# A change to a kernel

A Trainium2 kernel in raw Bass for eight cores. Each change is traced through the code before it is run; then its result is given, and at the end why.

## The inputs

From the reference program:

~~~python
D_MODEL = 1024
BATCH = 16
SEQ = 2048
DEPTH = 1
HEAD_DIM = 64
HEADS_PER_GROUP = 4
ATTN_GROUPS = ((128, 1), (512, 4), (2048, 16))
N_ATTN_HEADS = HEADS_PER_GROUP * len(ATTN_GROUPS)
ATTN_OUT_W = HEADS_PER_GROUP * HEAD_DIM
ROPE_DIM = HEAD_DIM // 4
ROPE_THETA = 500000.0
BLOCK = 128
SSM_CH_PER_GROUP = 16
SSM_GROUPS = 32
SSM_W = SSM_CH_PER_GROUP * SSM_GROUPS
SSM_STATE = 64
D_FF = -(-8 * D_MODEL // (3 * 256)) * 256
QKV_W = 3 * N_ATTN_HEADS * HEAD_DIM
GATE_W = 2 * D_MODEL
IN_W = QKV_W + SSM_W + GATE_W
RMS_EPS = 1e-6
NEG_INF = -1e30
def setup_inputs(seed: int = 0) -> dict:
    key = jax.random.key(seed)
    ks = jax.random.split(key, 24)
    f32 = jnp.float32
    nrm = lambda k, shape, scale: jax.random.normal(k, shape, f32) * scale
    x = jax.random.normal(ks[0], (BATCH, SEQ, D_MODEL), f32)
    norm_mix_g = 1.0 + nrm(ks[1], (DEPTH, D_MODEL), 0.05)
    w_in = nrm(ks[2], (DEPTH, D_MODEL, IN_W), D_MODEL ** -0.5)
    n_idx = jnp.arange(SSM_STATE, dtype=f32)
    ssm_a_re = -0.5 * jnp.exp(nrm(ks[3], (DEPTH, SSM_GROUPS, SSM_STATE), 0.05))
    ssm_a_im = math.pi * n_idx + nrm(ks[4], (DEPTH, SSM_GROUPS, SSM_STATE), 0.01)
    ssm_log_dt = jax.random.uniform(ks[5], (DEPTH, SSM_GROUPS), f32, math.log(1e-3), math.log(1e-1))
    ssm_b_re = nrm(ks[6], (DEPTH, SSM_GROUPS, SSM_STATE, SSM_CH_PER_GROUP), (2.0 * SSM_CH_PER_GROUP) ** -0.5)
    ssm_b_im = nrm(ks[7], (DEPTH, SSM_GROUPS, SSM_STATE, SSM_CH_PER_GROUP), (2.0 * SSM_CH_PER_GROUP) ** -0.5)
    ssm_c_re = nrm(ks[8], (DEPTH, SSM_GROUPS, SSM_CH_PER_GROUP, SSM_STATE), SSM_STATE ** -0.5)
    ssm_c_im = nrm(ks[9], (DEPTH, SSM_GROUPS, SSM_CH_PER_GROUP, SSM_STATE), SSM_STATE ** -0.5)
    ssm_d = nrm(ks[10], (DEPTH, SSM_GROUPS, SSM_CH_PER_GROUP), 1.0)
    w_glu = nrm(ks[11], (DEPTH, SSM_W, 2 * D_MODEL), SSM_W ** -0.5)
    w_attn_out = nrm(ks[12], (DEPTH, ATTN_OUT_W, D_MODEL), ATTN_OUT_W ** -0.5)
    w_out = nrm(ks[13], (DEPTH, D_MODEL, D_MODEL), D_MODEL ** -0.5)
    norm_ffn_g = 1.0 + nrm(ks[14], (DEPTH, D_MODEL), 0.05)
    w_ffn_gate = nrm(ks[15], (DEPTH, D_MODEL, D_FF), D_MODEL ** -0.5)
    w_ffn_up = nrm(ks[16], (DEPTH, D_MODEL, D_FF), D_MODEL ** -0.5)
    w_ffn_down = nrm(ks[17], (DEPTH, D_FF, D_MODEL), D_FF ** -0.5)
    norm_final_g = 1.0 + nrm(ks[18], (D_MODEL,), 0.05)
    return {"x": x, "norm_mix_g": norm_mix_g, "w_in": w_in,
            "ssm_a_re": ssm_a_re, "ssm_a_im": ssm_a_im, "ssm_log_dt": ssm_log_dt,
            "ssm_b_re": ssm_b_re, "ssm_b_im": ssm_b_im, "ssm_c_re": ssm_c_re,
            "ssm_c_im": ssm_c_im, "ssm_d": ssm_d, "w_glu": w_glu,
            "w_attn_out": w_attn_out, "w_out": w_out, "norm_ffn_g": norm_ffn_g,
            "w_ffn_gate": w_ffn_gate, "w_ffn_up": w_ffn_up, "w_ffn_down": w_ffn_down,
            "norm_final_g": norm_final_g}
~~~

## The kernel

This version passes the check below. Parts that the changes do not touch are left out, as marked.

~~~python
import math
from contextlib import ExitStack
import numpy as np
import ml_dtypes
import concourse.bass as bass
import concourse.mybir as mybir
from concourse.bass_utils import run_bass_kernel_spmd
F32 = mybir.dt.float32
BF16 = mybir.dt.bfloat16
AF = mybir.ActivationFunctionType
ALU = mybir.AluOpType
NCORES = 8
S = 2048
D = 1024
NSEQ = 2
DFF = 2816
NFC = DFF // 128
GROUPS = ((128, 1), (512, 4), (2048, 16))
MAGIC = 12582912.0
L = 16
NJ = L + 1
MAT_W = 5120
MAT_M3, MAT_M4, MAT_A, MAT_B = 1536, 2560, 3584, 4096
# ... lines 24 to 30 stand in the diff
class Signals:
    def __init__(self, nc, stack):
        self.nc, self.stack, self.made = nc, stack, {}
    def __getitem__(self, name):
        if name not in self.made:
            self.made[name] = self.stack.enter_context(self.nc.semaphore(name))
        return self.made[name]
def build_program():
    nc = bass.Bass("TRN2", target_bir_lowering=False)
    def din(name, shape, dt=F32):
        return nc.dram_tensor(name, list(shape), dt, kind="ExternalInput").ap()
    x = din("x", [NSEQ * S, D])
    wqkv = din("wqkv", [3, 128, 8 * 768])
    wu = din("wu", [128, 8 * 512])
    wdp = din("wdp", [4, 128, 26 * 256])
    wout = din("wout", [128, 8 * D])
    wgu = din("wgu", [11, 128, 16 * 256])
    wfd = din("wfd", [DFF, D])
    gains = din("gains", [3, D])
    s_lam = din("s_lam", [128, 96])
    s_b = din("s_b", [128, 2 * 512])
    s_c = din("s_c", [128, 2 * 512])
    s_d = din("s_d", [128, 128])
    c_cst = din("c_cst", [128, 8 + NJ])
    c_mrow = din("c_mrow", [128, 128])
    c_ident = din("c_ident", [128, 128], BF16)
    c_smask = din("c_smask", [128, 512], BF16)
    c_ropec = din("c_ropec", [128, 768])
    c_ropes = din("c_ropes", [128, 768])
    out = nc.dram_tensor("out", [NSEQ * S, D], F32, kind="ExternalOutput").ap()
# ... lines 61 to 65 left out
    with ExitStack() as top:
        top.enter_context(nc.allow_non_contiguous_dma(reason="strided token rows"))
        sg = Signals(nc, top)
# ... lines 69 to 73 left out
        identb = sb(top, "identb", [128, 128], BF16)
# ... lines 75 to 80 left out
        gain_at = -(-nc.sbuf_base // 32) * 32
        gain0 = sb(top, "gain0", [128, D], F32)
        r16 = sb(top, "r16", [128, 32], F32)
        ph = sb(top, "ph", [128, 32], F32)
        def small(name):
            return [sb(top, f"{name}{i}", [128, 1], F32) for i in range(2)]
        ss, rs = small("ss"), small("rs")
        fss, frs, oss, ors = small("fss"), small("frs"), small("oss"), small("ors")
        Z0 = -(-nc.sbuf_base // 1024) * 1024
        def at(name, kb, cols, dt=BF16):
            return nc.alloc_sbuf_tensor_at(name, [128, cols], dt, offset=Z0 + int(kb * 1024))
        h_fm = at("h_fm", 139, 8 * S)
        yact_fm = at("yact_fm", 171, 4 * S)
        attn_fm = at("attn_fm", 187, 2 * S)
        H3 = h_fm[:].rearrange("p (k t) -> p k t", k=8)
        AT3 = attn_fm[:].rearrange("p (j t) -> p j t", j=2)
        YA3 = yact_fm[:].rearrange("p (k t) -> p k t", k=4)
        xst = [at(f"xst{i}", kb, D, F32) for i, kb in enumerate((78, 82, 130, 134))]
        htm = [at(f"htm{i}", 86 + 2 * i, D) for i in range(2)]
        junk = at("junk", 90, D)
        wqs = [at(f"wg{i}", kb, 8 * 768) for i, kb in enumerate((92, 0))]
        W3s = [wqs[i][:].rearrange("p (k c) -> p k c", k=8) for i in (0, 1, 0)]
        vaug = [at(f"vaug{i}", 26 + 0.53125 * i, 260) for i in range(6)]
        qktm = [at(f"qktm{i}", 29.25 + i, 512) for i in range(3)]
        qkT = [at(f"qkT{i}", 32.25 + i, 512) for i in range(3)]
        prob = [at(f"prob{i}", 35.25 + 2 * i, 1024) for i in range(2)]
        probT = [at(f"probT{i}", 39.25 + 2 * i, 1024) for i in range(2)]
        ob = [at(f"ob{i}", 43.25 + 1.0625 * i, 264, F32) for i in range(4)]
        q8 = [at(f"q8{i}", 47.5 + 0.5 * i, 128, F32) for i in range(3)]
        rp = [[at(f"rp{i}_{k}", 49 + 0.5 * (2 * i + k), 128, F32) for k in range(2)] for i in range(3)]
# ... lines 111 to 117 stand in the diff
        den = at("den", 60.75, 4, F32)
        s_bs = at("s_bs", 68, 1024, F32)
        t5 = at("t5", 72, 512, F32)
        t6 = at("t6", 74, 512, F32)
        lam = at("lam", 76.5, 96, F32)
        dts, lrdt, tht, w1, w2, w3, nr, fre, fms = (at(n_, 76.875 + 0.125 * i, 32, F32)
                                                    for i, n_ in enumerate(("dts", "lrdt", "tht", "w1", "w2", "w3", "nr", "fre", "fms")))
        s_cs = at("s_cs", 104, 1024, F32)
        BX = at("BX", 108, 528, F32)
        BYs = at("BYs", 110.125, 512, F32)
        PR, PI, PRs, PIs, MAG, ANG, KT = (at(n_, 112.25 + 2.125 * i, NJ * 32, F32)
                                              for i, n_ in enumerate(("PR", "PI", "PRs", "PIs", "MAG", "ANG", "KT")))
        tq = at("tq", 120.75, 1024, F32)
        tr = at("tr", 124.75, 1024, F32)
        mrow = at("mrow", 138, 128, F32)
        s_ds = at("s_ds", 138.5, 128, F32)
        E = at("E", 12, 4 * NJ * 16, F32)
        te = at("te", 16.25, 4 * NJ * 16, F32)
        Qb = at("Qb", 20.5, 1024)
        KB = at("KB", 22.5, 256)
        MOa = [at(f"MOa{i}", kb, 1536) for i, kb in enumerate((187, 192))]
        MOb = [at(f"MOb{i}", kb, 1024) for i, kb in enumerate((190, 23))]
        tang = at("tang", 77, 2048, F32)
        tkk = at("tkk", 130, 2048, F32)
        wus = [at(f"wus{q_}", kb, 8 * 512) for q_, kb in enumerate((171, 77))]
        Y = at("Y", 61, 8192)
        U = at("U", 171, 8192)
        P1 = [at(f"P1{i}", 13 + i, 512) for i in range(2)]
        P2 = [at(f"P2{i}", 15 + i, 512) for i in range(2)]
        tab = [[at(f"tab{j}{k}", 17 + 4 * j + 2 * k, 512, F32) for k in range(2)] for j in range(2)]
        m1, m2, zz = (at(n_, 85 + 2 * i, 512, F32) for i, n_ in enumerate(("m1", "m2", "zz")))
        matg = [at(f"matg{i}", 117 + 3 * i, MAT_M3) for i in range(2)]
        maty = [at(f"maty{i}", 123 + 7 * i, MAT_W - MAT_M3) for i in range(2)]
        dpw = [at(f"dpw{i}", kb, 26 * 256) for i, kb in enumerate((104, 0, 117, 13))]
# ... lines 152 to 160 left out
        WGUt = [at(f"wgu{i}", kb, 16 * 256)
                for i, kb in enumerate((130, 104, 0, 117, 13, 139, 147, 155, 163, 171, 179))]
# ... lines 163 to 173 left out
        xr = [at(f"xr{i}", kb, D, F32) for i, kb in enumerate((72, 100))]
# ... lines 175 to 182 left out
        jv = cst[:, 8:8 + NJ].unsqueeze(2).to_broadcast([128, NJ, 32])
        def bc_j(t):
            return t[:].unsqueeze(1).to_broadcast([128, NJ, 32])
        def g16(ap):
            return ap.rearrange("p (g c) -> p g c", g=32)
        def bc16(ap):
            return ap.unsqueeze(2).to_broadcast([128, 32, 16])
        def powers(t, o, n):
            return t[:, 0:n * 32].rearrange("p (j g) -> p g j", g=32)[:, 4 * o:4 * o + 4, :].unsqueeze(3).to_broadcast([128, 4, n, 16])
        def chans(ap, o, n):
            return ap[:, 64 * o:64 * o + 64].rearrange("p (g c) -> p g c", g=4).unsqueeze(2).to_broadcast([128, 4, n, 16])
        def rope_part(t, gi, n):
            return t[:, gi * 256:(gi + n) * 256]
        def sp_setup_in(e):
# ... lines 197 to 199 left out
            e.dma_start(out=identb[:], in_=c_ident).then_inc(sg["ident_in"], 16)
# ... lines 201 to 279 left out
        def dve_table_step(e, ch, k):
            gs = slice(ch * 16, ch * 16 + 16)
            tv = tang[:].rearrange("p (g m) -> p g m", g=16)
            if k == 0:
# ... lines 284 to 287 left out
                e.tensor_tensor(out=tv, in0=ph[:, gs].unsqueeze(2).to_broadcast([128, 16, 128]),
                                in1=mrow[:].unsqueeze(1).to_broadcast([128, 16, 128]), op=ALU.mult).then_inc(sg["s_tstep"], 1)
# ... lines 290 to 338 left out
        def pe_mats_turn(e, o):
# ... lines 340 to 343 left out
            for i in range(8):
                ins = e.transpose(bfv(banks[6])[:, i * 128:(i + 1) * 128], Qb[:, i * 128:(i + 1) * 128], identb[:])
# ... lines 346 to 353 left out
        def act_mats_turn(e, o):
# ... lines 355 to 359 left out
            e.activation(out=m0[:, :, 0:128], in_=src, func=AF.Copy)
            e.activation(out=m0[:, :, 128:192], in_=src[:, :, 0:64], func=AF.Copy).then_inc(sg["s_m01"], 1)
        def act_mats_k(e, o):
# ... lines 363 to 365 left out
            e.activation(out=MOb[o % 2][:].rearrange("p (g n) -> p g n", g=4),
                         in_=E[:].rearrange("p (g n) -> p g n", g=4)[:, :, 16:272], func=AF.Copy).then_inc(sg["s_m3"], 1)
# ... lines 368 to 370 left out
            e.activation(out=KB[:, 16:256], in_=banks[6][:, 16:256], func=AF.Copy).then_inc(sg["s_kact"], 1)
# ... lines 372 to 401 left out
        for o_, s_ in enumerate(SETUP):
# ... lines 403 to 405 left out
        TURN_AT = {s_ + 3: o_ for o_, s_ in enumerate(SETUP)}
        K_AT = {s_ + 4: o_ for o_, s_ in enumerate(SETUP)}
        KDVE_AT = {s_ + 5: o_ for o_, s_ in enumerate(SETUP)}
        OUT_AT = {s_ + 4 - (o_ == 7): o_ for o_, s_ in enumerate(SETUP)}
        TOEP_AT = {s_ + 5 - (o_ == 7): o_ for o_, s_ in enumerate(SETUP)}
# ... lines 411 to 438 left out
        def pe_a(e, n):
# ... lines 440 to 442 left out
            for kc in range(8):
                ins = e.transpose(bfv(a_bank(n))[:, kc * 128:(kc + 1) * 128], htm[n % 2][:, kc * 128:(kc + 1) * 128], identb[:])
# ... lines 445 to 452 left out
        bAT = bfv(bPT).rearrange("p (h two i) -> p h two i", h=4, two=2)[:, :, 0, :]
        G1, G2 = 16, 32
        def tokv(ix, ap3):
            gi, dil, r_, n_, blk = BLOCKS[ix]
            return ap3.rearrange("p k (n i d) -> p k d n i", d=dil, i=128)[:, :, r_, n_, :]
        def fused(q, ix):
            return q == 1 or ix >= 16
        def att_rows(q, g, ix):
            gi, dil, r_, n_, blk = BLOCKS[ix]
            return att[g, q * S:(q + 1) * S, :].rearrange("(n i d) c -> d n i c", d=dil, i=128)[r_, n_]
        def heads(ap):
            return ap.rearrange("p (h e) -> p h e", h=4)
        def of_par(ap, par):
            return ap.rearrange("p (j par) -> p par j", par=2)[:, par, :]
# ... lines 467 to 469 left out
        for q_, first in enumerate((30, 26)):
# ... lines 471 to 476 left out
        T_TAIL = 2 * NBLK
# ... lines 478 to 498 left out
        def pe_c(e, q, t):
# ... lines 500 to 511 left out
            if t in UT_AT[q]:
# ... lines 513 to 519 left out
                for gl in range(4):
                    for k in range(2):
                        o_ = (gl * 2 + k) * 128
                        ins = e.transpose(bfv(t_bank(q, o))[:, o_:o_ + 128], YF[:, o * 4 + gl, k, :], identb[:])
# ... lines 524 to 568 left out
            if t in YT_AT[q]:
                ch = YT_AT[q][t]
                e.wait_ge(sg["c_gelu"], 2 * (q * 8 + 2 * ch + 2))
                for i in range(2):
                    for s_ in range(8):
                        ins = e.transpose(bfv(bC[i])[:, s_ * 128:(s_ + 1) * 128], Y4[:, i * 8 + s_, ch * 128:(ch + 1) * 128], identb[:])
                    ins.then_inc(sg["c_ytr"], 1)
        def act_c(e, q, t):
            if t in U_AT[q]:
# ... lines 578 to 582 left out
                e.activation(out=YI[:, :, L - 1 - i, :], in_=u_bank(q, i)[:, :].rearrange("p (g c) -> p g c", g=32), func=AF.Copy).then_inc(sg["c_u"], 1)
# ... lines 584 to 592 left out
            if t in YT_AT[q]:
                ch = YT_AT[q][t]
                e.wait_ge(sg["c_ytr"], q * 8 + ch * 2 + 2)
                e.activation(out=YA3[:, ch, :].rearrange("p (m s) -> p m s", s=L)[:, :, 8:16],
                             in_=bfv(bC[1]).rearrange("p (s m) -> p m s", s=8), func=AF.Copy).then_inc(sg["c_ycopyA"], 1)
        def dve_c(e, q, t):
            if t - 2 in GS_AT[q]:
# ... lines 600 to 604 left out
                for gl in range(4):
                    ms = slice(gl * 128, (gl + 1) * 128)
                    g = o * 4 + gl
                    ins = e.tensor_tensor_scan(out=zz[:, ms], data0=r16[:, g:g + 1].to_broadcast([128, 128]), data1=m1[:, ms],
# ... lines 609 to 631 left out
        def pool_c(e, q, t):
            if t - 2 in GS_AT[q]:
# ... lines 634 to 640 left out
                for k, P in enumerate((P1, P2)):
# ... lines 642 to 678 left out
        def pe_b(e, q):
            N0 = q * NBLK
            def proj(ix):
                n = N0 + ix
# ... lines 683 to 691 left out
                if ix >= 1:
                    e.wait_ge(sg["b_evac"], n)
                    e.wait_ge(sg["b_qkT"], N0 + max(ix - 1, 1))
# ... lines 695 to 697 left out
            def transp(ix):
                n = N0 + ix
                e.wait_ge(sg["b_rope"], n + 1)
                if ix >= 1:
                    e.wait_ge(sg["b_qkT"], n)
                    e.wait_ge(sg["b_evac"], N0 + min(ix + 2, NBLK))
                else:
                    e.wait_ge(sg["b_evac"], n + 1)
                for j in range(4):
                    ins = e.transpose(bT[:, j * 128:(j + 1) * 128], qktm[ix % 3][:, j * 128:(j + 1) * 128], identb[:])
                ins.then_inc(sg["b_tr"], 1)
            def scores(ix):
                n = N0 + ix
                kcur, kprev = qkT[ix % 3], qkT[(ix - 1) % 3]
                e.wait_ge(sg["b_qkT"], n + 1)
                lo = 0 if BLOCKS[ix][3] > 0 else 128
                for par in range(2):
                    if ix >= 1:
                        e.wait_ge(sg["b_exp"], 2 * (n - 1) + 1 + par)
                    if not fused(q, ix):
                        e.matmul(bS2[par][:, :].rearrange("p (j k) -> p j k", j=2)[:, :, lo:256], lhsT=identb[:],
                                 rhs=smask[:].rearrange("p (j k) -> p j k", j=2)[:, :, lo:256], start=True, stop=False)
                    pb = par * 64
                    for jj in range(2):
                        lhs = kcur[pb:pb + 64, jj * 128:(jj + 1) * 128]
                        ks = slice((2 + jj) * 128, (3 + jj) * 128)
                        if BLOCKS[ix][3] > 0:
                            e.matmul(bS2[par][:, jj * 256:jj * 256 + 128], lhsT=lhs, rhs=kprev[pb:pb + 64, ks], start=fused(q, ix), stop=fused(q, ix))
                        ins = e.matmul(bS2[par][:, jj * 256 + 128:jj * 256 + 256], lhsT=lhs, rhs=kcur[pb:pb + 64, ks], start=fused(q, ix), stop=fused(q, ix) or jj == 1)
                    ins.then_inc(sg["b_score"], 1)
            def pt(ix):
                n = N0 + ix
                e.wait_ge(sg["b_exp"], 2 * n + 2)
                if ix >= 1:
                    e.wait_ge(sg["b_ptcopy"], n)
                for h in range(4):
                    for half in ((0, 1) if BLOCKS[ix][3] > 0 else (1,)):
                        c_ = (2 * h + half) * 128
                        ins = e.transpose(bfv(bPT)[:, c_:c_ + 128], prob[ix % 2][:, c_:c_ + 128], identb[:])
                ins.then_inc(sg["b_pt"], 1)
            def pv(ix):
                n = N0 + ix
                prev = BLOCKS[ix][3] > 0
                e.wait_ge(sg["b_ptcopy"], n + 1)
                if q == 1 and ix == 0:
                    e.wait_ge(sg["d_x1"], 32)
                if 1 <= ix <= G1:
                    e.wait_ge(sg["b_o"], q * 16 + ix)
                elif ix > G1:
                    e.wait_ge(sg["b_fold"], q * 32 + ix - G1)
                for h in range(4):
                    dst = bO65[:, h * 65:(h + 1) * 65]
                    vs = slice(h * 65, (h + 1) * 65)
                    if prev:
                        e.matmul(dst, lhsT=probT[ix % 2][:, 2 * h * 128:(2 * h + 1) * 128], rhs=vaug[(ix - 1) % 6][:, vs], start=True, stop=False)
# ... lines 753 to 765 stand in the diff
            for k_ in range(4):
                if q == 0:
                    pe_a(e, k_)
                if k_ == 1:
                    transp(0)
                if k_ < 3:
                    proj(k_)
            e.wait_ge(sg["smask_in"], 16 * (q + 1))
            for ix in range(NBLK):
                scores(ix)
                if ix + 1 < NBLK:
                    transp(ix + 1)
                if q == 0 and ix + 4 < 16:
                    pe_a(e, ix + 4)
                if q == 1 and ix < 4:
                    pe_a(e, LATE + ix)
                if q == 0 and ix in TURN_AT:
                    pe_mats_turn(e, TURN_AT[ix])
# ... lines 784 to 791 stand in the diff
                    proj(ix + 3)
# ... lines 793 to 805 stand in the diff
                n = N0 + ix
                k = ix % 3
                e.wait_ge(sg["b_pqk"], n + 1)
                if ix >= 3:
                    e.wait_ge(sg["b_tr"], n - 2)
                    e.wait_ge(sg["b_rope"], n - 2)
                e.activation(out=q8[k][:].rearrange("p (h e) -> p h e", h=8),
                             in_=bQK[:, :].rearrange("p (h e) -> p h e", h=8)[:, :, 0:16], func=AF.Copy)
                e.activation(out=qktm[k][:], in_=bQK[:, :], func=AF.Copy).then_inc(sg["b_qk"], 1)
                e.wait_ge(sg["b_proj"], n + 1)
                if ix < 6:
                    e.wait_ge(sg["b_vinit"], 6 * q + ix + 1)
                else:
                    e.wait_ge(sg["b_pv"], n - 4)
                e.activation(out=heads(vaug[ix % 6][:])[:, :, 0:64], in_=heads(bV), func=AF.Copy).then_inc(sg["b_evac"], 1)
            def softmax(ix):
                n = N0 + ix
                cols = slice(0, 256) if BLOCKS[ix][3] > 0 else slice(128, 256)
                if ix >= 2:
                    e.wait_ge(sg["b_pt"], n - 1)
                for par in range(2):
                    e.wait_ge(sg["b_negmax"], 2 * n + 1 + par)
                    for h in (par, par + 2):
                        ins = e.activation(out=prob[ix % 2][:, h * 256:(h + 1) * 256][:, cols], in_=bS2[par][:, (h // 2) * 256:(h // 2 + 1) * 256][:, cols],
                                           func=AF.Exp, scale=-1.0 if fused(q, ix) else 0.125, bias=ob[ix % 4][:, 260 + h:261 + h])
                    ins.then_inc(sg["b_exp"], 1)
            def weight(ix):
                k = q * 32 + ix - G1
                e.wait_ge(sg["b_dm"], k + 1)
                if ix >= G1 + 2:
                    e.wait_ge(sg["b_mult"], k - 1)
                e.activation(out=wst[ix % 2][:], in_=dm[ix % 2][:], func=AF.Exp).then_inc(sg["b_w"], 1)
            def o_copy(ix):
                e.wait_ge(sg["b_pv"], N0 + ix + 1)
                e.activation(out=ob[ix % 4][:, 0:260], in_=bO65, func=AF.Copy).then_inc(sg["b_o"], 1)
            def attn_copy(ix):
# ... lines 842 to 851 stand in the diff
                act_a(e, 1)
            for k_ in range(3):
                evac(k_)
                if q == 0:
                    act_a(e, k_ + 2)
            if q == 0:
                act_a(e, 5)
            for ix in range(NBLK):
                if 0 <= ix - 2 < G1:
                    o_copy(ix - 2)
                softmax(ix)
                if ix >= G1:
                    weight(ix)
                if 2 * ix in YT_AT[q]:
                    act_c(e, q, 2 * ix)
                if 2 * ix not in YT_AT[q]:
                    act_c(e, q, 2 * ix)
                if ix + 3 < NBLK:
                    evac(ix + 3)
                if q == 1 and ix < 2:
                    act_a(e, LATE + 2 + ix)
                if q == 0:
                    if ix + 6 < 16:
                        act_a(e, ix + 6)
                    if ix in TURN_AT:
                        act_mats_turn(e, TURN_AT[ix])
                    if ix in K_AT:
# ... lines 879 to 892 stand in the diff
                n = N0 + ix
                e.wait_ge(sg["b_tr"], n + 1)
                if ix >= 3:
                    e.wait_ge(sg["b_score"], 2 * (n - 1))
                e.tensor_copy(out=qkT[ix % 3][:], in_=bT).then_inc(sg["b_qkT"], 1)
            def maxima(ix):
                n = N0 + ix
                lo = 0 if BLOCKS[ix][3] > 0 else 128
                if 4 <= ix < G2 + 4:
                    e.wait_ge(sg[f"ob{ix % 4}_out"], 16 * (8 * q + ix // 4))
                elif ix >= G2 + 4:
                    e.wait_ge(sg["b_attm"], q * 16 + ix - G2 - 3)
                    e.wait_ge(sg["b_mult"], q * 32 + ix - G1 - 3)
                if ix >= G1:
                    e.wait_ge(sg[f"st{ix % 4}_in"], 16 * (8 * q + (ix - G1) // 4 + 1))
                if q == 1 and ix == 0:
                    e.wait_ge(sg["smask_in"], 32)
                for par in range(2):
                    if fused(q, ix):
                        e.wait_ge(sg["b_score"], 2 * n + par + 1)
                        for h in (par, par + 2):
                            seen = bS2[par][:, (h // 2) * 256 + lo:(h // 2) * 256 + 256]
                            first = 3.0e38 if ix < G1 else st[ix % 4][:, 260 + h:261 + h]
                            ins = e.tensor_tensor_reduce(out=seen, in0=seen, in1=smask[:, lo:256], scale=-0.125, scalar=first,
                                                         op0=ALU.add, op1=ALU.min, accum_out=ob[ix % 4][:, 260 + h:261 + h])
                        ins.then_inc(sg["b_negmax"], 1)
                        continue
                    top_, nb = of_par(mx[ix % 2][:], par), of_par(ob[ix % 4][:, 260:264], par)
                    e.wait_ge(sg["b_score"], 2 * n + par + 1)
                    e.tensor_reduce(out=top_, in_=bS2[par][:, :].rearrange("p (j k) -> p j k", j=2)[:, :, lo:256],
                                    axis=mybir.AxisListType.X, op=ALU.max).then_inc(sg["b_max"], 1)
                    e.wait_ge(sg["b_max"], 2 * ix + par + 1)
                    if ix < G1:
                        e.tensor_scalar(out=nb, in0=top_, scalar1=-0.125, scalar2=None, op0=ALU.mult).then_inc(sg["b_negmax"], 1)
                    else:
                        e.scalar_tensor_tensor(out=nb, in0=top_, scalar=-0.125, in1=of_par(st[ix % 4][:, 260:264], par),
                                               op0=ALU.mult, op1=ALU.min).then_inc(sg["b_negmax"], 1)
            def ptcopy(ix):
                n = N0 + ix
                e.wait_ge(sg["b_pt"], n + 1)
                if ix >= 2:
                    e.wait_ge(sg["b_pv"], n - 1)
                if BLOCKS[ix][3] > 0:
                    e.tensor_copy(out=probT[ix % 2][:], in_=bfv(bPT)).then_inc(sg["b_ptcopy"], 1)
                else:
                    e.tensor_copy(out=probT[ix % 2][:].rearrange("p (h two q) -> p h two q", h=4, two=2)[:, :, 1, :],
                                  in_=bfv(bPT).rearrange("p (h two q) -> p h two q", h=4, two=2)[:, :, 1, :]).then_inc(sg["b_ptcopy"], 1)
            def fold(ix):
                k = q * 32 + ix - G1
                e.wait_ge(sg["b_pv"], N0 + ix + 1)
                e.wait_ge(sg["b_mult"], k + 1)
                e.tensor_tensor(out=ob[ix % 4][:, 0:260], in0=bO65, in1=opr[ix % 2][:, 0:260], op=ALU.add).then_inc(sg["b_fold"], 1)
            def divide(ix):
                k = q * 16 + ix - G2
                O3 = heads(ob[ix % 4][:, 0:260])
# ... lines 948 to 956 stand in the diff
                e.wait_ge(sg["ident_in"], 32)
                for t in range(2):
                    dve_a(e, t)
                    dve_a_evac(e, t)
                dve_setup_b(e)
            qkcopy(0)
            if q == 0:
                for t in range(2, 4):
                    dve_a(e, t)
                    dve_a_evac(e, t)
                dve_a(e, 4)
            for ix in range(NBLK):
                if ix - 2 >= G1:
                    fold(ix - 2)
                maxima(ix)
                if ix - 2 >= G2:
                    divide(ix - 2)
                if ix + 1 < NBLK:
                    qkcopy(ix + 1)
                if ix >= 1:
                    ptcopy(ix - 1)
                dve_c(e, q, 2 * ix)
                if q == 1 and ix < 4:
                    dve_a_evac(e, LATE + ix)
                    if ix < 3:
                        dve_a(e, LATE + ix + 1)
                if q == 0:
                    if ix + 4 < 16:
                        dve_a_evac(e, ix + 4)
# ... lines 986 to 995 left out
            fold(NBLK - 2)
            ptcopy(NBLK - 1)
            divide(NBLK - 2)
            dve_c(e, q, T_TAIL)
            dve_c(e, q, T_TAIL + 1)
            fold(NBLK - 1)
            divide(NBLK - 1)
        def pool_b(e, q):
            N0 = q * NBLK
            def rope(ix):
                n = N0 + ix
                gi, dil, r_, n_, blk = BLOCKS[ix]
# ... lines 1008 to 1011 left out
                cc = ropec[:, tix:tix + 16].unsqueeze(1).to_broadcast([128, 8, 16])
                ss_lo = ropes[:, tix:tix + 8].unsqueeze(1).to_broadcast([128, 8, 8])
                ss_hi = ropes[:, tix + 8:tix + 16].unsqueeze(1).to_broadcast([128, 8, 8])
# ... lines 1015 to 1024 left out
            def carry(ix):
# ... lines 1026 to 1028 left out
                e.wait_ge(sg["b_negmax"], 2 * (N0 + ix) + 2)
# ... lines 1030 to 1035 left out
                e.tensor_tensor(out=heads(opr[p][:, 0:260]), in0=heads(st[ix % 4][:, 0:260]),
                                in1=wst[p][:].unsqueeze(2).to_broadcast([128, 4, 65]), op=ALU.mult).then_inc(sg["b_mult"], 1)
# ... lines 1038 to 1051 left out
            for ix in range(-3, NBLK):
                if ix >= G1:
                    carry(ix)
                if ix + 3 < NBLK:
# ... lines 1056 to 1072 left out
                if ix == 14:
                    e.wait_ge(sg["b_proj"], N0 + 16)
# ... lines 1075 to 1083 left out
                if ix == 40:
                    e.wait_ge(sg["b_proj"], N0 + 32)
# ... lines 1086 to 1090 left out
        def sp_b(e, q):
# ... lines 1092 to 1100 left out
            for ix in range(NBLK):
                if ix < G2:
# ... lines 1103 to 1108 left out
                if G1 <= k < NBLK:
                    gi, dil, r_, n_, blk = BLOCKS[k]
                    for j in range(4):
                        e.wait_ge(sg[f"ob{j}_out"], 16 * (8 * q + (n_ + 1 if gi == 1 else 4 + r_ % 4 + 1)))
                    if k >= G1 + 4:
                        e.wait_ge(sg["b_mult"], q * 32 + k - G1 - 3)
                    e.dma_start(out=st[k % 4][:], in_=att_rows(q, gi - 1, k)).then_inc(sg[f"st{k % 4}_in"], 16)
                if q == 0:
                    if ix + 11 < 16:
                        sp_a(e, ix + 11)
                    sp_setup_out(e, ix)
                if ix == (27, 6)[q]:
                    sp_c_first(e, q)
                if ix in C_FIRST[q]:
                    load, o = C_FIRST[q][ix]
                    load(e, q, o)
                    if load == sp_c_gs:
                        sp_c_tab(e, q, o)
                sp_c(e, q, ix)
        def sp_setup_out(e, ix):
            if ix in OUT_AT:
                sp_mats_out(e, OUT_AT[ix])
            if ix in TOEP_AT:
                sp_mats_toeplitz(e, TOEP_AT[ix])
            if ix in TOUT_AT:
                sp_tables(e, TOUT_AT[ix])
        bG0, bG1, bAD, bZA, bZB = banks[0], banks[1], banks[2], banks[3], banks[4]
        bO = [banks[5], banks[6]]
        if_next = [(tb, dc) for tb in (1, 2, 3) for dc in (1, 3, 5, 7)] + [(4, 0)]
        LATE = 28
        HOOKS = [{pos: 16 + k for k, pos in enumerate(if_next)},
                 {pos: k for k, pos in enumerate([(2, 1), (2, 3), (2, 5), (2, 7)])}]
        LATER = [{pos: 15 + k for k, pos in enumerate(if_next) if k >= 1},
                 {pos: k for k, pos in enumerate([(2, 3), (2, 5), (2, 7), (3, 1)])}]
        def pool_d(e, q):
            e.wait_ge(sg["c_y"], 16 * (q + 1))
# ... lines 1145 to 1151 stand in the diff
        def sp_d(e, q):
            front = sp_a if q == 0 else sp_f
            def load(tt):
                n = q * 16 + tt
                if tt >= 4:
                    e.wait_ge(sg[f"d_x1{tt % 4}_out"], 16 * (n // 4))
                e.dma_start(out=xres[tt % 4][:], in_=x[rows_of(n), :]).then_inc(sg[f"d_x{tt % 4}_in"], 16)
            e.wait_ge(sg["c_ytr"], 8 * (q + 1))
            for tt in range(4):
                load(tt)
            for tb in range(4):
                for dc in range(8):
                    if (tb, dc) in HOOKS[q]:
                        front(e, HOOKS[q][(tb, dc)])
                for i in range(4):
                    tt = tb * 4 + i
                    n = q * 16 + tt
                    if q == 0 and tb == 3:
                        front(e, LATE + i)
                    e.wait_ge(sg["d_x1"], 2 * (n + 1))
                    e.dma_start(out=x1buf[rows_of(n), :], in_=xres[tt % 4][:]).then_inc(sg[f"d_x1{tt % 4}_out"], 16)
                    if i >= 1 and tt + 3 < 16:
                        load(tt + 3)
                    if i == 3 and tt + 4 < 16:
                        load(tt + 4)
        def pe_d(e, q):
            later = pe_a if q == 0 else pe_f_tr
            for tb in range(4):
                tsl = slice(tb * 512, (tb + 1) * 512)
                for dc in range(8):
                    n = (q * 4 + tb) * 8 + dc
                    W = DP3[dc // 2]
                    cs = slice((dc % 2) * 128, (dc % 2 + 1) * 128)
                    if tb == 0 and dc % 2 == 0:
                        e.wait_ge(sg[f"dp{dc // 2}_in"], 16 * (q + 1))
                    if tb == 0 and dc == 0:
                        e.wait_ge(sg["b_evac"], (q + 1) * NBLK)
                        e.wait_ge(sg["b_qkT"], (q + 1) * NBLK)
                    if n >= 1:
                        e.wait_ge(sg["d_sigA"], n)
                    for kc in range(8):
                        ins = e.matmul(bG0[:, :], lhsT=W[:, kc, cs], rhs=H3[:, kc, tsl], start=kc == 0, stop=kc == 7)
                    ins.then_inc(sg["d_g0"], 1)
                    if n >= 1:
                        e.wait_ge(sg["d_sigB"], n)
                    for kc in range(8):
                        ins = e.matmul(bG1[:, :], lhsT=W[:, 8 + kc, cs], rhs=H3[:, kc, tsl], start=kc == 0, stop=kc == 7)
                    ins.then_inc(sg["d_g1"], 1)
# ... lines 1200 to 1206 stand in the diff
                        e.wait_ge(sg["d_mulA"], n)
                    for kc in range(2):
                        ins = e.matmul(bAD[:, :], lhsT=W[:, 24 + kc, cs], rhs=AT3[:, kc, tsl], start=kc == 0, stop=kc == 1)
                    ins.then_inc(sg["d_ad"], 1)
                    if n >= 1:
                        e.wait_ge(sg["d_mulE"], 2 * n - 1)
                    for kc in range(4):
                        ins = e.matmul(bZA[:, :], lhsT=W[:, 16 + kc, cs], rhs=YA3[:, kc, tsl], start=kc == 0, stop=kc == 3)
                    ins.then_inc(sg["d_za"], 1)
                    if n >= 1:
                        e.wait_ge(sg["d_sigE"], n)
                    for kc in range(4):
                        ins = e.matmul(bZB[:, :], lhsT=W[:, 20 + kc, cs], rhs=YA3[:, kc, tsl], start=kc == 0, stop=kc == 3)
                    ins.then_inc(sg["d_zb"], 1)
                    if (tb, dc) in LATER[q]:
                        later(e, LATER[q][(tb, dc)])
                if tb == 0:
                    e.wait_ge(sg["wos_in"], 16 * (q + 1))
                for i in range(4):
                    n = q * 16 + tb * 4 + i
                    if i == 0:
                        if n >= 1:
                            e.wait_ge(sg["d_x1"], 2 * n)
                        e.wait_ge(sg["d_mrg"], (q * 4 + tb + 1) * 8 - 1)
                        for half in range(2):
                            for kc in range(7):
                                e.matmul(bO[half][:, :], lhsT=MG3[:, kc, 0:128], rhs=WO3[:, kc, half * 512:(half + 1) * 512], start=kc == 0, stop=False)
                        e.wait_ge(sg["d_mrg"], (q * 4 + tb + 1) * 8)
                        for half in range(2):
# ... lines 1236 to 1302 left out
        for b_ in range(NB):
            nn_ = 4 * (b_ + 1)
            if b_ + 1 < NB:
                order += [nn_, nn_ + 1]
            for i_ in range(4):
                if b_ + 1 < NB and i_ + 2 < 4:
                    order.append(nn_ + i_ + 2)
                order.append(("o", 4 * b_ + i_))
        for k_, what in enumerate(order):
            fsq[what] = k_
        def load_wgu(e, i):
            e.dma_start(out=WGUt[i][:], in_=wgu[i]).then_inc(sg[f"wgu{i % 5}_in"], 16)
        def load_wd(e, c):
            e.dma_start(out=WDF[c][:], in_=wfd[c * 128:(c + 1) * 128, :]).then_inc(sg["wdf_in"], 16)
        def pool_f(e):
            load_wgu(e, 0)
            for dp in range(4):
                e.wait_ge(sg["d_zb"], 56 + 2 * dp + 2)
                load_wgu(e, 1 + dp)
            for i in range(5, 11):
                e.wait_ge(sg[f"wgu{i % 5}_in"], 16 * (i // 5))
                load_wgu(e, i)
            for c in range(12):
                load_wd(e, c)
            e.wait_ge(sg["d_o"], 64)
            for c in range(12, NFC):
                load_wd(e, c)
        def sp_f(e, n):
            e.wait_ge(sg[f"d_x1{n % 4}_out"], 16 * (n // 4 + 1))
            if n >= 2:
# ... lines 1333 to 1339 stand in the diff
            if k >= 1:
                e.wait_ge(sg["f_squared"], k)
            e.activation(out=junkf[:], in_=t[:], func=AF.Square, accum_out=acc_[:, 0:1]).then_inc(sg["f_squared"], 1)
            e.wait_ge(sg["f_squared"], k + 1)
        def act_f(e, n):
            e.wait_ge(sg[f"xf{n % 2}_in"], 16 * (n // 2 + 1))
            act_square(e, xf[n % 2], fss[n % 2], fsq[n])
            if n >= 2:
                e.wait_ge(sg["f_recip"], n - 1)
            e.activation(out=frs[n % 2][:, 0:1], in_=fss[n % 2][:, 0:1], func=AF.Sqrt, scale=1.0 / D, bias=EPS).then_inc(sg["f_root"], 1)
        def dve_f(e, n):
            p = n % 2
            if n == 0:
                e.wait_ge(sg["gains_in"], 32)
            e.wait_ge(sg["f_root"], n + 1)
            e.reciprocal(out=frs[p][:, 0:1], in_=frs[p][:, 0:1]).then_inc(sg["f_recip"], 1)
            e.wait_ge(sg["f_recip"], n + 1)
            if n >= 2:
                e.wait_ge(sg["f_tr"], n - 1)
            e.scalar_tensor_tensor(out=h2tm[p][:], in0=xf[p][:], scalar=frs[p][:, 0:1], in1=gain1[:], op0=ALU.mult, op1=ALU.mult).then_inc(sg["f_normed"], 1)
        def pe_f_tr(e, n):
            e.wait_ge(sg["f_normed"], n + 1)
            if n >= 1:
                e.wait_ge(sg["f_evac"], n)
            for kc in range(8):
                ins = e.transpose(bfv(banks[7])[:, kc * 128:(kc + 1) * 128], h2tm[n % 2][:, kc * 128:(kc + 1) * 128], identb[:])
            ins.then_inc(sg["f_tr"], 1)
        def act_f_evac(e, n):
            i = n % 4
            e.wait_ge(sg["f_tr"], n + 1)
            e.activation(out=H2[:, :, i * 128:(i + 1) * 128], in_=bfv(banks[7]).rearrange("p (k t) -> p k t", k=8), func=AF.Copy).then_inc(sg["f_evac"], 1)
# ... lines 1371 to 1538 left out
def _host_consts():
# ... lines 1540 to 1550 left out
    for gi, (_, dil) in enumerate(GROUPS):
        nb = (S // dil) // 128
        for r_ in range(dil):
            for n_ in range(nb):
                blk = r_ * nb + n_
                pos = (r_ + dil * (128 * n_ + i)).astype(np.float32)
# ... lines 1557 to 1617 left out
~~~

## The check

Each version is built for the chip and then run in the instruction-level simulator with its race detector on. The run must end, and the outputs must be finite and agree with the reference within bounds. A version can fail by a data race, a semaphore race, a deadlock, NaN or inf, wrong values, a read of memory that it has not written, or a refusal by the build. The simulator fills memory that was never written with NaN and refuses most reads of bytes that still belong to an earlier tile. The race detector takes semaphore waits and drains, with what follows from them, as order. Queue order serves between TensorE's matmuls and transposes, except in the row-tile case below; on another engine it does not order a compute instruction's write after an earlier compute instruction's read, whatever the distance. It also counts as data races, when nothing orders them, two engines on one PSUM bank and 32-partition quadrant, reads included; two matmuls from different row tiles of one tiling mode into one bank and quadrant; and two Pool instructions in which different Q7 cores both read or both write the same 16 partitions, the cores being counted from each operand's start partition. A wait on an engine's compute instruction covers its earlier compute instructions. Most reads of SBUF or PSUM bytes last written under another tensor's name are refused, padding included.

## Change 1, to the kernel above

~~~diff
--- before.py
+++ after.py
@@ -24,7 +24,7 @@
 BLOCKS = []
 for _gi, (_w, _dil) in enumerate(GROUPS):
     _nb = (S // _dil) // 128
-    for _r in sorted(range(_dil), key=lambda r: (r % 4, r) if _dil == 16 else r):
+    for _r in sorted(range(_dil), key=lambda r: (r % 4 // 2, r // 4, r % 2) if _dil == 16 else (r, 0, 0)):
         for _n in range(_nb):
             BLOCKS.append((_gi, _dil, _r, _n, _r * _nb + _n))
 NBLK = len(BLOCKS)
@@ -111,7 +111,7 @@
         smask = at("smask", 52, 512)
         st = [at(f"st{i}", 53 + 1.0625 * i, 264, F32) for i in range(4)]
         opr = [at(f"opr{i}", 57.25 + 1.0625 * i, 264, F32) for i in range(2)]
-        attm = [at(f"attm{i}", 59.375 + 0.5 * i, 256) for i in range(2)]
+        attm = [at(f"attm{i}", kb, 256) for i, kb in enumerate((59.375, 59.875, 52.5))]
         mx = [at(f"mx{i}", 60.375 + 0.0625 * i, 4, F32) for i in range(2)]
         dm = [at(f"dm{i}", 60.5 + 0.0625 * i, 4, F32) for i in range(2)]
         wst = [at(f"wst{i}", 60.625 + 0.0625 * i, 4, F32) for i in range(2)]
@@ -753,13 +753,14 @@
                     ins = e.matmul(dst, lhsT=probT[ix % 2][:, (2 * h + 1) * 128:(2 * h + 2) * 128], rhs=vaug[ix % 6][:, vs], start=not prev, stop=True)
                 ins.then_inc(sg["b_pv"], 1)
             def attn_tr(ix):
-                k = q * 16 + ix - G2
-                e.wait_ge(sg["b_attm"], k + 1)
-                e.wait_ge(sg["b_ptcopy"], N0 + min(ix + 2, NBLK))
+                k = (q * 16 + ix - G2) // 2
+                e.wait_ge(sg["b_attm"], 2 * k + 2)
+                e.wait_ge(sg["b_ptcopy"], N0 + min(ix + 3, NBLK))
                 if ix > G2:
                     e.wait_ge(sg["b_attn"], k)
-                for j in range(2):
-                    ins = e.transpose(bAT[:, j, :], attm[ix % 2][:, j * 128:(j + 1) * 128], identb[:])
+                for par in range(2):
+                    for j in range(2):
+                        ins = e.transpose(bAT[:, 2 * par + j, :], attm[(ix + par) % 3][:, j * 128:(j + 1) * 128], identb[:])
                 ins.then_inc(sg["b_attr"], 1)
             if q == 0:
                 e.wait_ge(sg["ident_in"], 32)
@@ -784,8 +785,8 @@
                 if q == 0 and ix in K_AT:
                     pe_mats_k(e, K_AT[ix])
                 pe_c(e, q, 2 * ix)
-                if ix - 3 >= G2:
-                    attn_tr(ix - 3)
+                if ix - 4 >= G2 and ix % 2 == 0:
+                    attn_tr(ix - 4)
                 if ix >= 1:
                     pt(ix - 1)
                 if ix + 3 < NBLK:
@@ -793,13 +794,12 @@
                 pe_c(e, q, 2 * ix + 1)
                 if ix >= 1:
                     pv(ix - 1)
-            attn_tr(NBLK - 3)
+            attn_tr(NBLK - 4)
             pt(NBLK - 1)
             pe_c(e, q, T_TAIL)
             pv(NBLK - 1)
             pe_c(e, q, T_TAIL + 1)
             attn_tr(NBLK - 2)
-            attn_tr(NBLK - 1)
         def act_b(e, q):
             N0 = q * NBLK
             def evac(ix):
@@ -842,10 +842,10 @@
                 r_ = BLOCKS[ix][2]
                 if q == 0 and ix == G2:
                     e.wait_ge(sg["s_mats_out"], 8 * 64)
-                e.wait_ge(sg["b_attr"], q * 16 + ix - G2 + 1)
-                e.wait_ge(sg["b_ptcopy"], N0 + min(ix + 3, NBLK))
-                e.activation(out=AT3.rearrange("p j (i d) -> p j d i", d=16)[:, :, r_, :],
-                             in_=bAT[:, 0:2, :], func=AF.Copy).then_inc(sg["b_attn"], 1)
+                e.wait_ge(sg["b_attr"], q * 8 + (ix - G2) // 2 + 1)
+                e.wait_ge(sg["b_ptcopy"], N0 + min(ix + 4, NBLK))
+                e.activation(out=AT3.rearrange("p j (i d) -> p j i d", d=16)[:, :, :, r_:r_ + 2],
+                             in_=bAT.rearrange("p (d j) i -> p j i d", d=2), func=AF.Copy).then_inc(sg["b_attn"], 1)
             if q == 0:
                 act_setup_powers(e)
                 act_a(e, 0)
@@ -879,14 +879,13 @@
                         act_mats_k(e, K_AT[ix])
                     if ix in TFUNC_AT:
                         act_tables(e, TFUNC_AT[ix])
-                if ix - 3 >= G2:
-                    attn_copy(ix - 3)
+                if ix - 4 >= G2 and ix % 2 == 0:
+                    attn_copy(ix - 4)
                 act_c(e, q, 2 * ix + 1)
-            attn_copy(NBLK - 3)
+            attn_copy(NBLK - 4)
             act_c(e, q, T_TAIL)
             act_c(e, q, T_TAIL + 1)
             attn_copy(NBLK - 2)
-            attn_copy(NBLK - 1)
         def dve_b(e, q):
             N0 = q * NBLK
             def qkcopy(ix):
@@ -948,9 +947,9 @@
                 e.wait_ge(sg["b_fold"], q * 32 + ix - G1 + 1)
                 e.reciprocal(out=den[:], in_=O3[:, :, 64]).then_inc(sg["b_den"], 1)
                 e.wait_ge(sg["b_den"], k + 1)
-                if ix >= G2 + 2:
-                    e.wait_ge(sg["b_attr"], k - 1)
-                e.tensor_tensor(out=heads(attm[ix % 2][:]), in0=O3[:, :, 0:64], in1=den[:].unsqueeze(2).to_broadcast([128, 4, 64]),
+                if ix >= G2 + 3:
+                    e.wait_ge(sg["b_attr"], q * 8 + (ix - G2 - 3) // 2 + 1)
+                e.tensor_tensor(out=heads(attm[ix % 3][:]), in0=O3[:, :, 0:64], in1=den[:].unsqueeze(2).to_broadcast([128, 4, 64]),
                                 op=ALU.mult).then_inc(sg["b_attm"], 1)
             if q == 0:
                 dve_setup_powers(e)
@@ -1145,7 +1144,7 @@
             if q == 0:
                 for dp in (2, 3):
                     load_dp(e, dp)
-            e.wait_ge(sg["b_attn"], 16 * (q + 1))
+            e.wait_ge(sg["b_attn"], 8 * (q + 1))
             e.dma_start(out=wos[:], in_=wout).then_inc(sg["wos_in"], 16)
         def load_dp(e, dp):
             e.dma_start(out=dpw[dp][:], in_=wdp[dp]).then_inc(sg[f"dp{dp}_in"], 16)
@@ -1200,7 +1199,7 @@
                     if tb == 0 and dc == 0:
                         e.wait_ge(sg["b_exp"], 2 * (q + 1) * NBLK)
                         e.wait_ge(sg["b_ptcopy"], (q + 1) * NBLK)
-                        e.wait_ge(sg["b_attn"], 16 * (q + 1))
+                        e.wait_ge(sg["b_attn"], 8 * (q + 1))
                         e.wait_ge(sg["c_ycopyD"], 4 * (q + 1))
                         e.wait_ge(sg["c_ycopyA"], 4 * (q + 1))
                     if n >= 1:
@@ -1333,7 +1332,7 @@
                 e.wait_ge(sg["f_normed"], n - 1)
             e.dma_start(out=xf[n % 2][:], in_=x1buf[rows_of(n), :]).then_inc(sg[f"xf{n % 2}_in"], 16)
         def sp_gains(e):
-            e.wait_ge(sg["b_attn"], 32)
+            e.wait_ge(sg["b_attn"], 16)
             e.dma_start(out=gain1[:], in_=gains[1:2, :].partition_broadcast(128)).then_inc(sg["gains_in"], 16)
             e.dma_start(out=gain2[:], in_=gains[2:3, :].partition_broadcast(128)).then_inc(sg["gains_in"], 16)
         def act_square(e, t, acc_, k):
~~~

### Trace

1. The hunks, in order.
- `BLOCKS`: the order of the sixteen dil-16 residues changes.
- `attm`: a third slot is added, at 52.5 KiB.
- `attn_tr`: one call now transposes two blocks into four slices of `bAT` (the `bPT` bank). Its counts on `b_attm`, `b_ptcopy`, `b_attn` and `b_attr` change.
- The PE loop and tail call `attn_tr(ix - 4)` on even `ix` only.
- `attn_copy`: one ACT copy per pair, with two residues side by side in `AT3`. The ACT loop and tail match that.
- `divide`: uses `attm[ix % 3]` and a new `b_attr` count.
- `pool_d`, `pe_d` and `sp_gains`: `b_attn` totals are halved.

2. Block order. The key `(r % 4 // 2, r // 4, r % 2)` gives 0,1,4,5,8,9,12,13,2,3,6,7,10,11,14,15. Each even `ix` from 32 on has an even r, and r+1 follows it, so `r_:r_ + 2` is the right pair. The `st` load waits on `ob{j}_out` at 4 + r % 4 + 1, computed from the residue itself. At k=33, r=1 asks for 6 per slot, which blocks 20 to 23 provide. At k=41, r=3 asks for 8, from blocks 28 to 31. All of these are stored before ix 32, so the new order does not starve a load.

3. The third slot. `smask` is 512 bf16 = 1024 bytes at 52 KiB. `attm[2]` takes 512 bytes at 52.5 KiB, which is `smask[:, 256:512]`. Does anyone still read that half? The unfused matmul reads all 512 columns only for q=0, ix < 16. Fused blocks read `smask[:, lo:256]`. The first write of `attm[2]` is `divide(32)`, long after the `b_score` waits for block 15. For q=1 the mask arrives again (`smask_in` 32). The line that issues that load is left out. Upper-half reads do not occur in q=1, so no read of foreign bytes shows.

4. Operands and mapping. `bAT` is [p, 4, i], and the transposes fill slice 2*par + j. The copy's `(d j) -> j i d` reads d=par, and the output is [p, 2, 128, 2] on both sides. Both accesses are on ACT, which may read bf16 from PSUM. Blocks from 32 on have nb = 1, so n_ = 0: `pt` writes only the half-1 columns, and the four half-0 slices of `bAT` do not overlap them in bytes. The mapping is right.

5. Counts. q=0: `attn_tr(32)` has k=0 and waits for `b_attm` 2; `attn_tr(46)` has k=7 and waits for 16. `attn_copy(46)` waits for `b_attr` 8. Eight copies per q give `b_attn` 8 and 16, as the changed totals say. `divide(35)` waits for `b_attr` 1 (slot 2, used by block 32), `divide(36)` for 1, `divide(37)` for 2, `divide(47)` for 7. These cover the slot's previous reader.

6. Deadlock? `divide(37)` is in DVE iteration 39 and needs `attn_tr(34)`, in PE iteration 38. That needs `divide(35)` and `b_ptcopy` N0+37, i.e. `ptcopy(36)`, both in DVE iteration 37. In the tail `divide(47)` needs `attn_tr(44)`, which needs `divide(45)` and `ptcopy(46)` of iteration 47. No cycle appears.

7. The bank `bPT` has three users: PE (`pt`, `attn_tr`), DVE (`ptcopy`) and ACT (`attn_copy`). The Trainium skill's PSUM page says that two engines on one bank and quadrant collide even at disjoint columns, reads included. Take even ix=36. PE: `attn_tr(32)` waits for `b_ptcopy` N0+35, so `ptcopy(34)` is done. Then `pt(35)` follows in PE order. ACT: `attn_copy(32)` waits for `b_ptcopy` N0+36, so `pt(35)` and `ptcopy(35)` are done. Up to here the bank is quiet.

8. What holds the next PE write, `pt(36)` in PE iteration 37, until `attn_copy(32)` has finished? Before the change, each iteration had an `attn_tr` just before `pt`, with `e.wait_ge(sg["b_attn"], k)`; that ordered the previous copy. Now 37 is odd, so no `attn_tr` is called there. `pt(36)` itself waits for `b_exp` 2n+2 and `b_ptcopy` n, with n=N0+36. The second is exactly the count that releases `attn_copy(32)`, so one event frees both.

9. Could `b_exp` cover it? ACT iteration 36 issues `softmax(36)`, then `evac(39)`, then `attn_copy(32)`. A wait on `softmax(36)` covers only earlier ACT work, not the copy. Other PE waits of iteration 37 before `pt`: `scores(37)` wants `b_exp` of block 36 again and `b_qkT` of 37; `transp(38)` wants `b_evac` N0+40, i.e. `evac(39)`, which also precedes the copy on ACT. `proj(40)` comes after `pt(36)`. The DVE chain (`qkcopy`, `ptcopy(35)`) and the Pool ropes do not wait for `b_attn`. Nothing printed there orders the copy before the write.

10. Could `pe_c(74)` carry such a wait? Some of its lines are left out. It acts only at its scheduled `t`, and it would need an ACT increment placed after the copy. PE iterations 39, 41, 43, 45 and 47 have no `attn_tr` wait either, for both q, so a chance wait would have to exist at each one.

11. The DVE side has the same hole: `ptcopy(36)` waits for `pt(36)` only and reads the bank that ACT may still be reading. In the tail, `attn_tr(44)` waits for `b_attn` k=6 and `attn_tr(46)` for 7, so the last two pairs are ordered.

12. Weighing: mapping, counts, slots and totals close. The unordered pair is the ACT read in `attn_copy(32)` against the PE write in `pt(36)` on one bank and the same quadrants, which the check counts as a data race even though the columns differ. It depends on missing order rather than on timing. The forecast is a data race, first met at q=0 near iteration 37.

Verdict before the run: it fails with a data race (chance of passing: 6 in 100).

### Result

The version failed with a data race.

~~~text
PsumBankConflict: PSUM bank conflict (core 0): PE WRITE(bank4) and the earlier Activation READ(bank4) both use PSUM bank 4, partitions 0-31, and nothing orders them: the earlier instruction is Activation instruction #419 and engine PE is only synchronized with Activation instructions through #418.
Prior Instruction I-18280 : ACT Activation out=[dt.bfloat16@attn_fm_45_set:[[4096, 128], [16, 256], [1, 2]]] in=[dt.bfloat16@bank4_set:[[1024, 128], [256, 2], [1, 128], [512, 2]], 0, 1, 0] func=ActivationFunctionType.Copy  update:S[b_attn]++1
Current Instruction I-5671 :  PE Matmult out=[dt.bfloat16@bank4_set+128:[[1024, 128], [1, 128]]] in=[dt.bfloat16@identb_set:[[128, 128], [1, 128]], dt.bfloat16@prob0_67_set+128:[[1024, 128], [1, 128]]] start_tensor_calc=True stop_tensor_calc=True is_transpose=True tile_size=(128, 128) tile_position=(0, 0) 
~~~

## Trying a fix

Steps 8 and 11 found it. The Activation read at offset 0 of attn_fm (r=0) is `attn_copy(32)`, #419; the PE transpose of `prob0` at bank4 column 128 is `pt(36)`. PE is synchronized only through #418. Each even `pt` from 36 needs the preceding pair's `b_attn` count.

~~~diff
--- before.py
+++ after.py
@@ -731,4 +731,6 @@
                 if ix >= 1:
                     e.wait_ge(sg["b_ptcopy"], n)
+                if ix >= G2 + 4 and ix % 2 == 0:
+                    e.wait_ge(sg["b_attn"], q * 8 + (ix - G2 - 4) // 2 + 1)
                 for h in range(4):
                     for half in ((0, 1) if BLOCKS[ix][3] > 0 else (1,)):
~~~

`pt(36)` now waits for count 1 and `pt(46)` for 6 at q=0, 8 more at q=1. `ptcopy(36)` follows through `b_pt`. `attn_copy(32)` needs only `attn_tr(32)`, `pt(35)` and `ptcopy(35)`, all before `pt(36)`, so no cycle appears. The tail keeps its waits in `attn_tr`. The remaining risk is a left-out reuse of the `attm[2]` bytes or of the bank, which rested on the old order. Chance of passing: 84 in 100.

The patched version passed the check.

The run confirms that one wait in `pt` cures the race, the `ptcopy` side included; the patched version was not run on a chip. It takes away the overlap of the pair's copy with the next `pt`, which was the race, and keeps pairs, slot and order. The PE loop, ahead of `pt` in odd iterations, would do too. "needs only" is false: `attn_copy(32)` also follows `softmax(36)`, `evac(39)` and, at q=0, `s_mats_out`; none needs `pt(36)`.

## Why change 1 failed

The deciding rule is in the task's check and in the Trainium skill's PSUM page: two engines on one bank and quadrant collide, disjoint columns included. Before the change, `attn_tr` ran just before `pt` in each of these iterations, and its `e.wait_ge(sg["b_attn"], k)` ordered the previous copy. A chip that overlaps the two can raise the collision error, and the ACT read would mostly return wrong data; not run.

The trace in hindsight. The forecast was right, and steps 8 and 9 decided it: `b_ptcopy` N0+36 frees both, `b_exp` stops at `softmax(36)`, and `b_evac` stops at `evac(39)`.

Step 2, "All of these are stored before ix 32", is false: `fold(ix - 2)` writes block 31 in DVE iteration 33, so its store follows that; the loads that need it are still not starved.

Step 11, "waits for `pt(36)` only", is false: `ptcopy(36)` also waits for `b_pv` N0+35, that is `pv(34)`, which orders no copy. The DVE gap is closed in the patched version through `pt`. The count of 6 orders `attn_copy(42)` only before `attn_tr(44)`, not before the earlier `pt(46)`, which is the iteration 47 that step 10 lists.

Steps 3 and 10 rested on left-out lines, the mask reload and parts of `pe_c`; the message settles step 10 for `attn_copy(32)` and `pt(36)`, and the patched version simulates step 3 without a fault.

To carry over. When a per-block step on a shared PSUM bank is batched into every second iteration, list the waits it carried for its neighbours on the same engine, and check in the iterations without it that each other engine's next access to the same bank and quadrant, a read or a write, is still ordered after the batched step's read.
